# A change to a kernel

A Trainium2 kernel in raw Bass. Each change is traced through the code before it is run; then its result is given, and at the end why.

## The inputs

From the reference program:

~~~python
D_MODEL = 1024
BATCH = 1
SEQ = 256
DEPTH = 2
CHUNK = 64
N_A_LAYERS = DEPTH // 2
N_B_LAYERS = DEPTH - N_A_LAYERS
MIX_WIDTH = D_MODEL
MEM_TOKENS = 256
MEM_HEADS = 4
MEM_WIDTH = D_MODEL // 4
MEM_HEAD_DIM = MEM_WIDTH // MEM_HEADS
A_WIDTH = MIX_WIDTH - MEM_WIDTH
A_HEADS = 4
A_HEAD_DIM = A_WIDTH // A_HEADS
A_CONV = 4
B_HEAD_DIM = 64
B_HEADS = A_WIDTH // B_HEAD_DIM
B_WIDTH = B_HEADS * B_HEAD_DIM
BAND_CHUNKS = 9
BAND = BAND_CHUNKS * CHUNK
KV_PAD = BAND - CHUNK
MAX_REL = 128
REL_SIZE = MAX_REL + CHUNK
D_FF = ((8 * D_MODEL // 3 + 127) // 128) * 128
FFN_CONV = 3
A_IN = 4 * A_WIDTH + 2 * A_HEADS + MEM_WIDTH
B_IN = B_WIDTH + MEM_WIDTH
EPS = 1e-6
GRID_W = 64
CTX_LEN = 256
NA_HEADS = 8
NA_HEAD_DIM = 64
NA_WIDTH = NA_HEADS * NA_HEAD_DIM
NA_KH = 8
NA_KW = 16
HG_HEADS = 4
HG_KEY_DIM = 128
HG_VAL_DIM = 128
HG_KEY = HG_HEADS * HG_KEY_DIM
HG_VAL = HG_HEADS * HG_VAL_DIM
HG_CHUNK = 32
D_FF_2 = 2816
CONV_W = 3
N_EVEN = (DEPTH + 1) // 2
N_ODD = DEPTH // 2
def setup_inputs(seed=0):
    out = dict(first_inputs(seed))
    for name, value in second_inputs(seed + 1).items():
        if name != "x":
            out[name + "_2"] = value
    return out
def setup_inputs(seed=0):
    import zlib
    import numpy as np
    out = dict(_drawn_inputs(seed))
    spreads = {}
    factors = {'a_conv_b': 6.293,
     'ffn_conv_b': 3.687,
     'norm_mix_w_2': 4.556,
     'norm_ffn_w_2': 5.873,
     'na_rpb_2': 8.0,
     'hg_lb_logits_2': 8.0,
     'hg_norm_w_2': 8.0,
     'od_conv_b_2': 64.0,
     'ffn_conv_b_2': 8.0,
     'final_norm_w_2': 8.228}
    for name, (base, spread) in spreads.items():
        noise = np.random.default_rng([zlib.crc32(name.encode()), seed]).standard_normal(out[name].shape)
        drawn = base * np.exp(spread * noise) if base else spread * noise
        out[name] = __import__('jax').numpy.asarray(drawn.astype(out[name].dtype))
    for name, factor in factors.items():
        out[name] = (out[name] * factor).astype(out[name].dtype)
    return out
~~~

## The kernel

This version passes the check below. Parts that the changes do not touch are left out, as marked.

~~~python
import concourse.bass as bass
from concourse import mybir
from contextlib import ExitStack
FP = mybir.dt.float32
FR = mybir.dt.float32r
U32 = mybir.dt.uint32
ACT = mybir.ActivationFunctionType
ALU = mybir.AluOpType
AXX = mybir.AxisListType.X
P = 128
D = 1024
KB = D // P
T = 256
# ... lines 14 to 54 left out
        self.unit, self.kind, self.half, self.src = unit, kind, half, src
        self.number, self.banked = number, banked
def plan():
    jobs, unit, number, banked, last, ada, seen, split = {}, 0, 0, 0, [], {}, 0, [0]
# ... lines 59 to 71 left out
        jobs[name] = out
# ... lines 73 to 78 left out
JOBS, NU, LAST, ADA, SPLIT = plan()
# ... lines 80 to 111 left out
def build(nc, io, out):
    JN = JOBS
    with ExitStack() as ctx:
        def sb(name, shape, dt=FP):
            return ctx.enter_context(nc.sbuf_tensor(name, shape, dt))
# ... lines 117 to 123 left out
        h_hi = sb("h_hi", [P, KB, 512], FR)
        h_lo = sb("h_lo", [P, KB, 512], FR)
        mix_hi = sb("mix_hi", [P, KB, T], FR)
        mix_lo = sb("mix_lo", [P, KB, T], FR)
        hd_hi = sb("hd_hi", [P, 2, T], FR)
        hd_lo = sb("hd_lo", [P, 2, T], FR)
        vec = sb("vec", [P, NVEC])
        con = sb("con", [P, NCON])
        ones = sb("ones", [P, P])
        gw = sb("gw", [P, KB, 8])
        lb = sb("lb", [P, 4, 2, HGH])
# ... lines 135 to 140 stand in the diff
        arena = sb("arena", [P, arena_floats])
        def area(at, *shape):
            n = 1
            for s in shape:
                n *= s
            assert at + n <= arena_floats, (at, n)
            a = arena[:, at:at + n]
            if len(shape) == 1:
                return a
            if len(shape) == 2:
                return a.rearrange("p (a b) -> p a b", b=shape[1])
            return a.rearrange("p (a b c) -> p a b c", b=shape[1], c=shape[2])
# ... lines 153 to 180 left out
        g_tm = area(12416, 2, 8)
        g_col = area(12432, 2, 4)
        m_sel = area(12440, 4, P)
# ... lines 184 to 189 stand in the diff
        bqm = area(6656, 2, T)
        band = area(7168, BH, 384)
        ctxx = area(0, KB, T)
# ... lines 193 to 214 left out
        def vc(name, c=0, n=1):
            at = VECS[name][0] + c
            return vec[:, at:at + n]
# ... lines 218 to 225 left out
        Dn = [psum(f"D{i}") for i in range(4)]
# ... lines 227 to 241 left out
        T_B = memory_tiles(1, bqm, (b_p, b_t), "b_qm") + \
# ... lines 243 to 251 left out
        WIDE = ([Dn[0], Dn[1], L[1]], [Dn[2], Dn[3]], [N0[:, 0:T], L[0][:, 0:T]])
        ld = {n: sem(f"ld_{n}") for n in ("x", "mem", "vec", "con", "gate", "ctx", "band", "nbias", "hcons")}
# ... lines 254 to 256 left out
        job_done, job_evac = sem("job_done"), sem("job_evac")
        out_done = sem("out_done")
# ... lines 259 to 265 stand in the diff
            "at_sc", "at_max", "at_exp", "at_nrm", "at_tp", "at_pt", "at_o", "bias_ready", "hgf_sig", "hgq_silu",
# ... lines 267 to 273 stand in the diff
        def evacuated(name):
            j = JOBS[name][0]
            return j.banked
        def stored(name):
            return JOBS[name][-1].banked + 1
        def used(v):
            return raw_used[v % RING], v // RING + 1
        def finished(name):
            return JOBS[name][-1].number + 1
        block = ctx.enter_context(nc.Block())
        @block.sync
        def _(sp):
# ... lines 286 to 296 left out
            for k in range(KB):
                sp.wait_ge(R["t_done"], KB * N_FINAL + k + 1)
# ... lines 299 to 301 left out
        def _(gp):
            def windows(ap, pattern):
                return bass.AP(tensor=ap.tensor, offset=ap.offset, ap=pattern)
            nc.gpsimd.memset(ones[:], 1.0).then_inc(R["ones_set"], 1)
# ... lines 306 to 311 left out
            gp.wait_ge(R["rs_done"], 3)
# ... lines 313 to 320 left out
            gp.wait_ge(R["h_lo_done"], KB * 7)
            gp.dma_start(t[:].rearrange("p k n -> p (k n)")[:, 0:1536], io["hcons"]).then_inc(ld["hcons"], 16)
            gp.wait_ge(R["mix_lo_done"], MIX["hg"])
            gp.dma_start(nbias, io["nax"]).then_inc(ld["nbias"], 16)
        @block.scalar
        def _(act):
            A = nc.scalar
            made, stats, applied, copied = [0], [0], [0], [0]
            def hi(v):
# ... lines 330 to 332 left out
                A.activation(whi[v % RING][:], raw[v % RING][:], ACT.Copy).then_inc(unit_hi, 1)
            def rows_out():
                name, j = MODS[copied[0]]
                act.wait_ge(*used(j.unit))
                if copied[0]:
                    act.wait_ge(R["ada_turned"], copied[0])
                A.activation(ada_row[:], m_rows, ACT.Copy).then_inc(R["ada_out"], 1)
                copied[0] += 1
            def upto(v):
                while made[0] <= min(v, NU - 1):
                    if made[0] not in ADA_UNITS:
                        hi(made[0])
                    made[0] += 1
            def jobs(name, after=None):
                for n, j in enumerate(JOBS[name]):
                    upto(j.unit + 2)
                    if after:
                        act.wait_ge(job_evac, j.banked + 1)
                        after(n, j)
            def square(src, i):
                A.activation(sq[:, 2 * i:2 * i + 2, :], src[:, 2 * i:2 * i + 2, :], ACT.Square) \
                    .then_inc(R["sq_done"], 1)
            def root():
                stats[0] += 1
                act.wait_ge(R["rv_done"], stats[0])
                A.activation(rs[:], var[:], ACT.Sqrt).then_inc(R["rs_done"], 1)
            def stat(src, ready):
                for i in range(4):
                    act.wait_ge(*ready(i))
                    square(src, i)
                root()
            def apply(shift=None, col=0, before=None):
                base = KB * applied[0]
                applied[0] += 1
                if before:
                    act.wait_ge(job_done, before)
                for k in range(KB):
                    act.wait_ge(R["t_done"], base + k + 1)
                    dst = h_hi[:, k, col:col + T]
                    if shift is None:
                        A.activation(dst, t[:, k, :], ACT.Copy).then_inc(R["h_hi_done"], 1)
                    else:
# ... lines 375 to 380 stand in the diff
                for i in range(n + 5):
                    if i < n:
# ... lines 383 to 386 left out
                        A.activation(a["p"][g % 3][:, 0:a["w"]], SB_[g % len(SB_)][:, 0:a["w"]], ACT.Exp,
# ... lines 388 to 407 left out
                    if kind == 1 and j in after:
                        act.wait_ge(job_evac, j.banked + 1)
                        after[j]()
            def ffn(name, f, func):
                j0, u0, b0 = JOBS[name][0].number, JOBS[name][0].unit, JOBS[name][0].banked
                def wh(r, i):
                    s = (u0 + r) % RING
                    act.wait_ge(raw_full[s], i * 16 + 16 * ((u0 + r) // RING + 1))
                    act.wait_ge(job_done, i * 3 + (j0 + r - RING + 1))
                    A.activation(whi[s][:], raw[s][:], ACT.Copy).then_inc(unit_hi, 1)
                def gate(i):
                    act.wait_ge(job_evac, i * 2 + (b0 + 1))
                    A.activation(f_s, f_y, func).then_inc(R["ffn_act"], 1)
                def hidden(i, down):
                    act.wait_ge(job_evac, i * 2 + (b0 + 2))
                    if down is not None:
                        act.wait_ge(job_done, down)
                    A.activation(hd_hi[:], f_h, ACT.Copy).then_inc(R["hdh_done"], 1)
                upto(u0 + 2)
                gate(0)
                upto(u0 + 3)
                hidden(0, None)
                upto(u0 + 4)
                gate(1)
                upto(u0 + 5)
                upto(u0 + 6)
                hidden(1, j0 + 5)
                with act.Fori(2, NI - 1) as i:
                    wh(1, i)
                    gate(i)
                    wh(2, i)
                    wh(3, i)
                    hidden(i, i * 3 + (j0 + 2))
                made[0] = u0 + 3 * (NI - 1) + 1
                i = NI - 1
                upto(u0 + 3 * i + 1)
                gate(i)
                upto(u0 + 3 * i + 2)
                upto(u0 + 3 * i + 3)
                hidden(i, i * 3 + (j0 + 2))
                upto(u0 + 3 * i + 4)
# ... lines 449 to 454 left out
            A.activation(h_hi[:, :, T:512], t[:], ACT.Copy).then_inc(R["ctx_hi"], 1)
# ... lines 456 to 460 left out
            A.activation(sc[:].rearrange("p k n -> p (k n)"), vc("cc", 0, 16), ACT.Silu).then_inc(R["cc_ready"], 1)
# ... lines 462 to 465 left out
            def q_silu(n, j):
                dst = (aq if n < 3 else ak)[:, 2 * (n % 3):2 * (n % 3) + 2, :]
                A.activation(dst, m_y[n % 2], ACT.Silu).then_inc(R["q_silu"], 1)
            def o_sig(n, j):
                dst = ao[:, 2 * n:2 * n + 2, :]
                A.activation(dst, dst, ACT.Sigmoid).then_inc(R["o_sig"], 1)
# ... lines 472 to 474 left out
            A.activation(g_row[0:4, 2, :], g_row[0:4, 2, :], ACT.Exp).then_inc(R["gate_e"], 1)
            act.wait_ge(R["gate_e"], 1)
            A.activation(g_row[0:4, 2, :], g_row[0:4, 2, :], ACT.Ln, bias=1.0).then_inc(R["gate_l"], 1)
            jobs("a_qk", lambda n, j: q_silu(n + 2, j))
            act.wait_ge(R["row_ready"], 1)
            A.activation(g_row[0:4, 5, :], g_row[0:4, 5, :], ACT.Exp, scale=-1.0).then_inc(R["em_exp"], 1)
            def output_gate(n):
                j = JOBS["a_o"][n]
                act.wait_ge(job_evac, j.banked + 1)
# ... lines 484 to 486 left out
            for h in range(MH + 1):
                if h < MH:
# ... lines 489 to 491 left out
                    A.activation(m_e, m_arg, ACT.Exp).then_inc(R["ml_e"], 1)
# ... lines 493 to 495 left out
                if h:
# ... lines 497 to 500 left out
                    A.activation(m_sq[:, 0, :], Dn[2][:, 0:T], ACT.Square).then_inc(R["ml_sq"], 1)
# ... lines 502 to 509 left out
            upto(JOBS["mv1"][0].unit)
            act.wait_ge(R["ml_rv"], MH)
            A.activation(m_v, m_v, ACT.Sqrt).then_inc(R["ml_rs"], 1)
            for i in range(2):
                act.wait_ge(R["ml_h"], 4 * i + 4)
                A.activation(mix_hi[:, 3 * i:3 * i + 3, :], m_hm[:, 3 * i:3 * i + 3, :], ACT.Copy) \
# ... lines 516 to 542 stand in the diff
            def silu(a):
                A.activation(a, a, ACT.Silu).then_inc(R["hgq_silu"], 1)
            def of(name, half=0):
                act.wait_ge(job_evac, JOBS[name][half].banked + 1)
# ... lines 547 to 551 left out
            A.activation(lb[:, 0:2], lb[:, 0:2], ACT.Exp).then_inc(R["lb_exp"], 1)
            for e in range(2 * HGH + 2):
                s = e % 2
                if e < 2 * HGH:
                    act.wait_ge(R["hg_fg"], e + 1)
                    A.activation(s_b[s], s_fg[s], ACT.Ln).then_inc(R["hg_g"], 1)
                if 0 < e <= 2 * HGH:
# ... lines 559 to 561 left out
                    A.activation(s_kt.rearrange("p a b -> p (a b)"), Dn[1][:], ACT.Copy).then_inc(R["hg_kdt"], 1)
                    rows_out()
                if e < 2 * HGH:
# ... lines 565 to 567 left out
                    A.activation(s_q[s], s_b[s][:, 0:T], ACT.Exp).then_inc(R["hg_e"], 1)
                    A.activation(s_k[s], s_b[s][:, 0:T], ACT.Exp, scale=-1.0).then_inc(R["hg_e"], 1)
                    ends = s_b[s][:, CH - 1:T:CH] if s == 0 else s_b[s][:, 0:T:CH]
                    A.activation(s_dec[s][:], ends, ACT.Exp).then_inc(R["hg_e"], 1)
                    act.wait_ge(R["hg_bd"], e + 1)
                    A.activation(s_bd[s], s_bd[s], ACT.Exp).then_inc(R["hg_e"], 1)
# ... lines 574 to 595 left out
                if e >= 2 and e % 2 == 0:
                    h = e // 2 - 1
                    act.wait_ge(R["hg_o"], e)
                    A.activation(hf[1][:, h, 0:T], N0[:, 0:T], ACT.Copy).then_inc(R["hg_sq"], 1)
                    A.activation(hf[0][:, h, 0:T], N0[:, 0:T], ACT.Square).then_inc(R["hg_sq"], 1)
                if e >= 3 and e % 2 == 1:
                    h = (e - 3) // 2
                    act.wait_ge(R["hg_rv"], h + 1)
                    A.activation(rs[:], var[:], ACT.Sqrt).then_inc(R["hg_rs"], 1)
# ... lines 605 to 618 left out
            def o_round(n, j):
                if n % 2:
                    act.wait_ge(R["od_h"], n // 2 + 1)
                    A.activation(mix_hi[:, n - 1:n + 1, :], ocv, ACT.Copy).then_inc(R["mix_hi_done"], 1)
# ... lines 623 to 629 left out
        def _(dve):
            V = nc.vector
            steps, made, stats, applied, rounded = [0], [0], [0], [0], [0]
            def step(ins):
                ins.then_inc(dve_step, 1)
                steps[0] = steps[0] + 1
            def sync():
                dve.wait_ge(dve_step, steps[0])
# ... lines 638 to 641 left out
            def upto(v):
                while made[0] <= min(v, NU - 1):
                    if made[0] not in ADA_UNITS:
                        lo(made[0])
                    made[0] += 1
            def bank(j):
                return L[j.banked % 2]
            def jobs(name, evac, after={}):
                for n, j in enumerate(JOBS[name]):
                    upto(j.unit + 2)
                    dve.wait_ge(job_done, j.number + 1)
                    evac(n, j, bank(j)).then_inc(job_evac, 1)
                    if n in after:
                        after[n]()
            def pair(ap):
                return ap.rearrange("p (a b) -> p a b", b=T)
            def stat(dim=D):
                dve.wait_ge(R["ss_done"], stats[0] + 1)
                stats[0] += 1
                step(V.tensor_scalar(var[:], N0[:, 0:T], 1.0 / dim, EPS, ALU.mult, ALU.add))
                sync()
                V.reciprocal(var[:], var[:]).then_inc(R["rv_done"], 1)
            def apply(g, src=None, dst=None, shift=None, col=0, before=None, to_h=True):
                src = x if src is None else src
                dst = t if dst is None else dst
                dve.wait_ge(R["rs_done"], stats[0])
                if before:
                    dve.wait_ge(job_done, before)
                for k in range(KB + 1):
                    if k < KB:
                        V.scalar_tensor_tensor(dst[:, k, :], src[:, k, :], g(k), rs[:], ALU.mult, ALU.mult) \
                            .then_inc(R["t_done"], 1)
                    if to_h and k:
                        q = k - 1
                        dve.wait_ge(R["h_hi_done"], rounded[0] + q + 1)
                        a, b = h_lo[:, q, col:col + T], h_hi[:, q, col:col + T].bitcast(FP)
                        if shift is None:
                            V.tensor_tensor(a, t[:, q, :], b, ALU.subtract).then_inc(R["h_lo_done"], 1)
                        else:
                            V.scalar_tensor_tensor(a, t[:, q, :], shift(q), b, ALU.add, ALU.subtract) \
                                .then_inc(R["h_lo_done"], 1)
# ... lines 683 to 688 stand in the diff
                        if n == 0:
                            ins = V.tensor_scalar(y[:, c, :], src[:, c, :], w(c), bias(c), ALU.mult, ALU.add)
                        else:
                            a, b = (0, T - o) if o > 0 else (-o, T)
                            d = y[:, c, o:T] if o > 0 else y[:, c, 0:T + o]
                            ins = V.scalar_tensor_tensor(d, src[:, c, a:b], w(c), d, ALU.mult, ALU.add)
                        if n == len(taps) - 1 and c == 1:
                            return ins
                        step(ins)
                    sync()
            def attention(tl, t0, g0, mixbase, banks, beside={}, evac=None, after={}):
                n = len(tl)
                SB_, PT_, OB = banks
                for i in range(n + 4):
# ... lines 703 to 714 left out
                    if i >= 4 and (i - 4) % 4 == 3:
# ... lines 716 to 718 left out
                        V.tensor_tensor(mix_lo[:, m, :], OB[(g0 + gg) % 2], mix_hi[:, m, :].bitcast(FP),
                                        ALU.subtract).then_inc(R["mix_lo_done"], 1)
                    kind, j = beside.get(i - 1, (None, None))
                    if kind == 0:
                        upto(j.unit + 2)
                    elif kind == 1:
                        dve.wait_ge(job_done, j.number + 1)
# ... lines 726 to 732 stand in the diff
                        return V.tensor_tensor(dst, dst, pair(b[:]), ALU.add)
# ... lines 734 to 741 stand in the diff
                def wl(r, i):
                    s = (u0 + r) % RING
                    dve.wait_ge(unit_hi, i * 3 + (SPLIT[u0] + r + 1))
                    V.tensor_tensor(wlo[s][:], raw[s][:], whi[s][:].bitcast(FP), ALU.subtract).then_inc(raw_used[s], 1)
                def tap(i, n):
                    def col(c):
                        o = i * 8 + (at + 4 * c + n)
                        return vec[:, o:o + 1] if isinstance(i, int) else vec[:, bass.ds(o, 1)]
# ... lines 750 to 757 stand in the diff
                    V.tensor_tensor(f_h, f_s, pair(u_bank[:]), ALU.mult).then_inc(job_evac, 1)
                def hidden(i):
# ... lines 760 to 765 stand in the diff
                hidden(0)
                upto(u0 + 4)
                convolve(1, j0 + 2)
                upto(u0 + 5)
                multiply(1, j0 + 3)
# ... lines 771 to 777 stand in the diff
                    convolve(i, i * 3 + (j0 - 1))
                    wl(2, i)
# ... lines 780 to 782 left out
                steps[0] = n0 + per * (NI - 3)
# ... lines 784 to 792 left out
                for n in range(4):
                    if n < 3:
                        dve.wait_ge(R["down_done"], 3 * f + n + 1)
                    else:
# ... lines 797 to 803 stand in the diff
                            ins = V.scalar_tensor_tensor(dst, Dn[n][:, c * T:c * T + T], gate(2 * n + c), dst,
                                                         ALU.mult, ALU.add)
                            if c:
# ... lines 807 to 812 stand in the diff
                .then_inc(R["ctx_lo"], 1)
            upto(1)
# ... lines 815 to 817 left out
            stat()
            apply(lambda k: vc("mix_g", k))
            jobs("mv0", to_mkv(0, 1))
            def qk_conv(n, j, b):
                if n >= 2:
                    dve.wait_ge(R["q_silu"], n - 1)
# ... lines 824 to 886 left out
            def numerator(h):
# ... lines 888 to 890 left out
                dve.wait_ge(R["o_sig"], min(h + 1, 3))
# ... lines 892 to 930 left out
            upto(JOBS["mv1"][0].unit)
            for i in range(2):
                b3 = slice(3 * i, 3 * i + 3)
                dve.wait_ge(R["ml_h"], 4 * i + 4)
                dve.wait_ge(R["mix_hi_done"], MIX["memA"] + i + 1)
                V.tensor_tensor(mix_lo[:, b3, :], m_hm[:, b3, :], mix_hi[:, b3, :].bitcast(FP), ALU.subtract) \
# ... lines 937 to 957 stand in the diff
                V.memset(band[64:128, :, P + 192:P + 256], NEG).then_inc(R["bias_ready"], 1)
            stores = {}
            for n in range(3):
                if n:
                    stores[JOBS[f"kv_k{n}"][0]] = store_k(n)
                stores[JOBS[f"kv_v{n}"][0]] = store_v(n)
# ... lines 964 to 973 stand in the diff
                step(V.tensor_tensor(mod[:, layer, :, :], m_cols[:, 48 * layer:48 * layer + 48, :], bias, ALU.add))
                sync()
                for n, (slot, blk, c, name, at) in enumerate(gains):
                    ins = V.scalar_tensor_tensor(gain[:, slot, :], mod[:, layer, blk:blk + KB, c], 1.0,
                                                 vc(name, at, KB), ALU.add, ALU.mult)
                    if n == len(gains) - 1:
                        ins.then_inc(R["mod_ready"], 1)
                    else:
                        step(ins)
                dve.wait_ge(R["mod_ready"], layer + 1)
# ... lines 984 to 989 left out
            dve.wait_ge(R["h_lo_done"], rounded[0])
# ... lines 991 to 999 left out
            V.tensor_tensor(lb[:, 1], lg[:, 1], lb[:, 2], ALU.subtract).then_inc(R["lb_in"], 1)
# ... lines 1001 to 1014 left out
            def values(h):
                if h == 2:
                    dve.wait_ge(job_evac, JOBS["e_hi1"][0].banked + 1)
# ... lines 1018 to 1021 left out
            def forget(e):
                h, d = e // 2, e % 2
                dve.wait_ge(R["hgf_sig"], 4 * (h // 2) + 2 * d + h % 2 + 1)
                V.tensor_scalar(s_fg[d], hf[d][:, h, :], lb[:, 3, d, h:h + 1], lb[:, 2, d, h:h + 1],
                                ALU.mult, ALU.add).then_inc(R["hg_fg"], 1)
# ... lines 1027 to 1032 left out
            def decays(e):
                d = e % 2
                dve.wait_ge(R["hg_g"], e + 1)
                order = (lambda ap: ap[:, ::-1]) if d else (lambda ap: ap)
# ... lines 1037 to 1138 left out
            def short_conv(n):
                dve.wait_ge(job_evac, JOBS["o_cu"][2 * n + 1].banked + 1)
                at = VECS["od_conv"][0] + 8 * n
                if n:
                    dve.wait_ge(R["mix_lo_done"], MIX["na"] + n)
# ... lines 1144 to 1147 left out
                dve.wait_ge(R["mix_hi_done"], MIX["na"] + n + 1)
                V.tensor_tensor(mix_lo[:, 2 * n:2 * n + 2, :], ocv, mix_hi[:, 2 * n:2 * n + 2, :].bitcast(FP),
                                ALU.subtract).then_inc(R["mix_lo_done"], 1)
            for n, j in enumerate(JOBS["o_cu"]):
                upto(j.unit + 2)
                dve.wait_ge(job_done, j.number + 1)
                c_or_u(n, j, bank(j)).then_inc(job_evac, 1)
                dve.wait_ge(job_evac, j.banked + 1)
# ... lines 1156 to 1161 left out
            stat()
            apply(lambda k: vc("fin_w2", k), to_h=False)
        @block.tensor
        def _(pe):
            mm = nc.tensor.matmul
            stats, h_in = [0], [0]
            def mm3(dst, w, h, start, stop):
# ... lines 1169 to 1175 stand in the diff
                c0, cw = {"lat": (0, T), "lat2": (T, T), "mix": (0, T), "ctx": (T, T), "both": (0, 512)}[j.src]
                if 0 in parts:
                    pe.wait_ge(*used(j.unit))
                    if j.banked >= 2:
                        pe.wait_ge(job_evac, j.banked - 1)
                b = L[j.banked % 2]
                halves = (0,) if j.kind == "fm2" else parts
                def product(part, k, start, stop):
                    if j.kind in ("fm", "ffn"):
                        dst = b[:, part * T:part * T + T]
                        W = [q[:, k, part * P:part * P + P] for q in w]
                        H = [q[:, k, c0:c0 + cw] for q in rows]
                    elif j.kind == "fm2":
                        dst = b[:]
                        W = [q[:, k, j.half * P:j.half * P + P] for q in w]
                        H = [q[:, k, :] for q in rows]
                    else:
                        dst = b[:, part * 256:part * 256 + 256]
                        at = (c0 if j.kind == "tm" else j.half * T) + part * P
                        W = [q[:, k, at:at + P] for q in rows]
                        H = [q[:, k, :] for q in w]
                    return mm3(dst, W, H, start, stop)
                if first:
                    for n, k in enumerate(order):
                        if h_base is not None:
                            pe.wait_ge(R["h_lo_done"], h_base + k + 1)
                        if mixed is not None:
# ... lines 1203 to 1217 stand in the diff
                        after[n]()
            def turn(n):
                pe.wait_ge(R["ada_out"], n + 1)
                for c in range(2):
                    ins = mm(m_cols[:, 2 * n + c, :], ada_row[:, c * P:c * P + P], cn("fold"), start=True, stop=True)
                ins.then_inc(R["ada_turned"], 1)
            def modulate(n, first=False):
# ... lines 1225 to 1234 left out
            def sums(i):
                pe.wait_ge(R["sq_done"], 4 * stats[0] + i + 1)
                for k in (2 * i, 2 * i + 1):
                    ins = mm(N0[:, 0:T], ones[:, 0:P], sq[:, k, :], start=k == 0, stop=k == KB - 1)
                if i == 3:
                    ins.then_inc(R["ss_done"], 1)
                    stats[0] += 1
# ... lines 1242 to 1253 stand in the diff
                wide = banks is WIDE
                for i in range(n + 3):
                    if i < n:
# ... lines 1257 to 1259 left out
                        if a["needs"]:
                            pe.wait_ge(job_evac, stored(a["needs"]))
# ... lines 1262 to 1284 left out
                    if i >= 3:
# ... lines 1286 to 1291 left out
                        dst = OB[(g0 + gg) % 2][pr:pr + 64, c:c + P]
                        for kb, v in enumerate(a["v"]):
# ... lines 1294 to 1300 stand in the diff
                    s = (u0 + r) % RING
                    pe.wait_ge(raw_used[s], i + ((u0 + r) // RING + 1))
                    pe.wait_ge(job_evac, i * 2 + (b0 + which - 1))
                    b = L[(b0 + which) % 2]
                    w = [q[s][:].rearrange("p (k n) -> p k n", n=256) for q in (whi, wlo)]
                    for part in range(2):
# ... lines 1307 to 1322 left out
                def last_down():
# ... lines 1324 to 1327 left out
                    for c in range(KB):
                        for kt in range(2):
                            ins = mm3(Dn[c // 2][:, (c % 2) * T:(c % 2) * T + T],
                                      [q[:, kt, c * P:c * P + P] for q in w],
                                      [q[:, kt, :] for q in (hd_hi, hd_lo)], False, kt == 1)
# ... lines 1333 to 1339 stand in the diff
                down(1, 1, first=True)
                with pe.Fori(2, NI - 1) as i:
# ... lines 1342 to 1344 left out
                i = NI - 1
                chunk(-1, i, 0)
# ... lines 1347 to 1353 stand in the diff
            stat()
            jobs("mv0")
            def gate_products():
                pe.wait_ge(ld["gate"], 16)
                for tb in range(2):
                    for k in range(KB):
                        ins = mm(M0[:, 8 * tb:8 * tb + 8], t[:, k, tb * P:tb * P + P], gw[:, k, :],
# ... lines 1361 to 1396 left out
            pe.wait_ge(R["q_silu"], 6)
            pe.wait_ge(R["cc_ready"], 1)
            pe.wait_ge(R["rows_clear"], 1)
            pe.wait_ge(R["mix_lo_done"], MIX["memA"])
            scores(0)
            job(JOBS["a_o"][1])
            for h in range(MH):
# ... lines 1404 to 1412 left out
                weighted(Dn[3][:, 0:T], lambda s: ones[:, 0:P]).then_inc(R["ml_num"], 1)
                if h < 2:
                    job(JOBS["a_o"][2], parts=(h,))
                pe.wait_ge(R["ml_sq"], 2 * h + 2)
                mm(N0[:, 0:T], ones[:, 0:P], m_sq[:, 0, :], start=True, stop=False)
                mm(N0[:, 0:T], ones[hp, 0:P], m_sq[hp, 1, :], start=False, stop=True).then_inc(R["ml_ss"], 1)
                modulate(2 * h, h == 0)
                modulate(2 * h + 1)
# ... lines 1421 to 1434 stand in the diff
            pe.wait_ge(R["mod_ready"], 1)
            jobs("e_ff0", fresh=True)
# ... lines 1437 to 1439 left out
            pe.wait_ge(job_evac, stored("e_hi0"))
            def head_sums(h):
                pe.wait_ge(R["hg_sq"], 2 * h + 2)
                mm(N0[:, T:512], ones[:, 0:P], hf[0][:, h, 0:T], start=True, stop=True).then_inc(R["hg_ss"], 1)
            for e in range(2 * HGH):
# ... lines 1445 to 1459 left out
                if e == 4:
                    pe.wait_ge(job_evac, stored("e_hi1"))
# ... lines 1462 to 1487 left out
            pe.wait_ge(R["mix_lo_done"], MIX["hg"])
            pe.wait_ge(job_evac, evacuated("e_out"))
# ... lines 1490 to 1497 left out
def kernel(**inputs):
# ... lines 1499 to 1502 left out
    def rows(m):
        return np.ascontiguousarray(m.T.reshape(KB, P, -1).transpose(1, 0, 2))
# ... lines 1505 to 1547 left out
    parts = {
# ... lines 1549 to 1582 left out
    row, col = (1 - i // 64)[:, None, None] + np.arange(6)[None, :, None], (63 - c[:, None, None]) + cc[None]
# ... lines 1584 to 1600 left out
~~~

## The check

Each version is built for the chip and then run in the instruction-level simulator with its race detector on. The run must end, and the outputs must be finite and agree with the reference within bounds. A version can fail by a data race, a semaphore race, a deadlock, NaN or inf, wrong values, a read of memory that it has not written, or a refusal by the build. The simulator fills memory that was never written with NaN and refuses most reads of bytes that still belong to an earlier tile.

## Change 1, to the kernel above

~~~diff
--- before.py
+++ after.py
@@ -135,6 +135,7 @@
         rs = sb("rs", [P, T])
         var = sb("var", [P, T])
         sc = sb("sc", [P, KB, 2])
+        rs_col = sb("rs_col", [P, 2])
         mod = sb("mod", [P, 2, 48, 2])
         gain = sb("gain", [P, 5, KB])
         arena_floats = 14848
@@ -184,6 +185,7 @@
         f_y = area(8704, 2, T)
         f_s = area(9216, 2, T)
         f_h = area(9728, 2, T)
+        f_g = area(10240, 2, T)
         bk = area(2048, 6, T)
         bv = area(3584, 2, 768)
         bq = area(5120, 6, T)
@@ -259,7 +261,7 @@
         dve_step, act_step = sem("dve_step"), sem("act_step")
         R = {n: sem(n) for n in (
             "ones_set", "cc_ready", "rows_clear", "ada_out", "ada_turned", "ctx_hi", "ctx_lo", "sq_done", "ss_done", "rv_done", "rs_done", "t_done",
-            "h_hi_done", "h_lo_done", "x_ready", "mod_ready", "q_silu", "o_sig",
+            "h_hi_done", "h_lo_done", "rs_turn", "x_ready", "mod_ready", "q_silu", "o_sig",
             "gate_tm", "gate_sum", "gate_T", "gate_in", "gate_e", "gate_l", "row_ready", "em_exp", "em_ready",
             "acol_T", "acol_ready", "ml_s", "ml_arg", "ml_e", "ml_mask", "ml_p", "ml_num", "ml_sq", "ml_ss",
             "ml_post", "ml_rv", "ml_rs", "ml_h", "mix_hi_done", "mix_lo_done", "ffn_act", "hdh_done", "hdl_done", "down_done",
@@ -267,7 +269,7 @@
             "lb_in", "lb_exp", "hg_fg", "hg_g", "hg_b", "hg_bd", "hg_e", "hg_kd", "hg_vb", "hg_att", "hg_kdt",
             "hg_am", "hg_u", "hg_st", "hg_o", "hg_sq", "hg_ss", "hg_rv", "hg_rs", "hg_h", "od_h")}
         MIX = {"memA": 2, "ml": 4, "memB": 6, "B": 12, "hg": 16, "na": 20, "od": 24}
-        N_FINAL = 11
+        N_FINAL = 7
         def pieces(h):
             b = 3 * (h // 2)
             return (b, b + 1, 0) if h % 2 == 0 else (b + 2, b + 1, 64)
@@ -375,6 +377,10 @@
                         A.activation(dst, t[:, k, :], ACT.Identity, bias=shift(k)).then_inc(R["h_hi_done"], 1)
             def ffn_parts(n):
                 return lambda i: (R["x_ready"], 4 * n + i + 1)
+            def rows_hi(g, i, col=0):
+                for c in (2 * i, 2 * i + 1):
+                    A.activation(h_hi[:, c, col:col + T], x[:, c, :], ACT.Identity, scale=g(c)) \
+                        .then_inc(R["h_hi_done"], 1)
             def attention(tl, t0, g0, banks, beside={}, after={}):
                 n = len(tl)
                 SB_, PT_, OB = banks
@@ -516,27 +522,35 @@
                     .then_inc(R["mix_hi_done"], 1)
             jobs("mk1")
             jobs("mv1")
-            jobs("a_out", lambda n, j: square(x, n))
+            def a_rows(n, j):
+                square(x, n)
+                rows_hi(lambda k: vc("ffn_g", k), n)
+            jobs("a_out", a_rows)
             root()
-            apply()
             ffn("ffn0", 0, ACT.Silu)
-            stat(x, ffn_parts(0))
-            apply(before=finished("ffn0"))
-            apply(col=T)
+            for i in range(4):
+                act.wait_ge(R["x_ready"], i + 1)
+                square(x, i)
+                rows_hi(lambda k: vc("kv_g", k), i)
+            for i in range(4):
+                rows_hi(lambda k: vc("mix_g", KB + k), i, T)
+            root()
             jobs("kv_k0")
             jobs("b_qm")
             attention(T_B, len(T_A), 2, NARROW, BESIDE_B)
             upto(JOBS["b_out"][0].unit + 1)
-            jobs("b_out", lambda n, j: square(x, n))
+            def b_rows(n, j):
+                square(x, n)
+                rows_hi(lambda k: vc("ffn_g", KB + k), n)
+            jobs("b_out", b_rows)
             root()
-            apply()
             ffn("ffn1", 1, ACT.Silu)
             stat(x, ffn_parts(1))
             applied[0] += 1
             stat(ctxx, lambda i: (ld["ctx"], 16))
             act.wait_ge(R["mod_ready"], 1)
             apply(lambda k: mod[:, 0, k, 1:2], T)
-            stat(x, lambda i: (R["t_done"], KB * 5 + 2 * i + 2))
+            stat(x, lambda i: (R["t_done"], KB * 1 + 2 * i + 2))
             apply(lambda k: mod[:, 0, k, 0:1])
             def f_sig(d, h):
                 A.activation(hf[d][:, h, :], hf[d][:, h, :], ACT.Sigmoid).then_inc(R["hgf_sig"], 1)
@@ -683,6 +697,15 @@
                 applied[0] += 1
                 if to_h:
                     rounded[0] += KB
+            def rows_lo(g, i, col=0):
+                for c in (2 * i, 2 * i + 1):
+                    dve.wait_ge(R["h_hi_done"], rounded[0] + c + 1)
+                    V.scalar_tensor_tensor(h_lo[:, c, col:col + T], x[:, c, :], g(c), h_hi[:, c, col:col + T].bitcast(FP),
+                                           ALU.mult, ALU.subtract).then_inc(R["h_lo_done"], 1)
+                if i == 3:
+                    rounded[0] += KB
+            def over_rows(ap):
+                return ap.unsqueeze(1).to_broadcast([P, 2, T])
             def conv(y, src, taps, bias, offsets):
                 for n, (w, o) in enumerate(zip(taps, offsets)):
                     for c in range(2):
@@ -726,7 +749,10 @@
                         evac[j](bank(j)).then_inc(job_evac, 1)
                     if i in after:
                         after[i]()
-            def residual(name, gate=None):
+            def residual(name, gate=None, g=None):
+                def rows(n):
+                    dve.wait_ge(job_evac, JOBS[name][n].banked + 1)
+                    rows_lo(g, n)
                 def evac(n, j, b):
                     if gate is None:
                         dst = x[:, 2 * n:2 * n + 2, :]
@@ -734,8 +760,10 @@
                     d = [x[:, 2 * n + c, :] for c in range(2)]
                     step(V.scalar_tensor_tensor(d[0], b[:, 0:T], gate(2 * n), d[0], ALU.mult, ALU.add))
                     return V.scalar_tensor_tensor(d[1], b[:, T:512], gate(2 * n + 1), d[1], ALU.mult, ALU.add)
-                jobs(name, evac)
-            def ffn(name, f, offsets, gate=None):
+                jobs(name, evac, {} if g is None else {n: (lambda n=n: rows(n - 1)) for n in range(1, 4)})
+                if g is not None:
+                    rows(3)
+            def ffn(name, f, offsets, gate=None, scaled=True, g=None):
                 j0, u0, b0 = JOBS[name][0].number, JOBS[name][0].unit, JOBS[name][0].banked
                 at = VECS["ffn_conv"][0] + 8 * NI * f
                 g_bank, u_bank = L[b0 % 2], L[(b0 + 1) % 2]
@@ -750,8 +778,13 @@
                     return col
                 def convolve(i, g_job):
                     dve.wait_ge(job_done, g_job + 1)
-                    conv(f_y, pair(g_bank[:]), [tap(i, n) for n in range(3)], tap(i, 3), offsets) \
-                        .then_inc(job_evac, 1)
+                    if scaled:
+                        conv(f_y, pair(g_bank[:]), [tap(i, n) for n in range(3)], tap(i, 3), offsets) \
+                            .then_inc(job_evac, 1)
+                    else:
+                        step(V.tensor_tensor(f_g, pair(g_bank[:]), over_rows(rs[:]), ALU.mult))
+                        sync()
+                        conv(f_y, f_g, [tap(i, n) for n in range(3)], tap(i, 3), offsets).then_inc(job_evac, 1)
                 def multiply(i, u_job):
                     dve.wait_ge(job_done, u_job + 1)
                     dve.wait_ge(R["ffn_act"], i + (f * NI + 1))
@@ -760,6 +793,9 @@
                     dve.wait_ge(R["hdh_done"], i + (f * NI + 1))
                     V.tensor_tensor(hd_lo[:], f_h, hd_hi[:].bitcast(FP), ALU.subtract).then_inc(R["hdl_done"], 1)
                 upto(u0 + 2)
+                if not scaled:
+                    stat()
+                    dve.wait_ge(R["rs_done"], stats[0])
                 convolve(0, j0)
                 upto(u0 + 3)
                 multiply(0, j0 + 1)
@@ -771,7 +807,7 @@
                 upto(u0 + 6)
                 hidden(1)
                 n0 = steps[0]
-                per = 5
+                per = 5 if scaled else 6
                 with dve.Fori(2, NI - 1) as i:
                     steps[0] = (i - 2) * per + n0
                     wl(1, i)
@@ -797,7 +833,13 @@
                         dve.wait_ge(job_done, finished(name))
                     if gate is None:
                         dst = x[:, 2 * n:2 * n + 2, :]
-                        V.tensor_tensor(dst, dst, pair(Dn[n][:]), ALU.add).then_inc(R["x_ready"], 1)
+                        part = f_y if n % 2 else f_g
+                        step(V.tensor_tensor(part, pair(Dn[n][:]), over_rows(rs[:]), ALU.mult))
+                        sync()
+                        V.tensor_tensor(dst, dst, part, ALU.add).then_inc(R["x_ready"], 1)
+                        if g is not None and n:
+                            dve.wait_ge(R["x_ready"], 4 * f + n)
+                            rows_lo(g, n - 1)
                     else:
                         for c in range(2):
                             dst = x[:, 2 * n + c, :]
@@ -807,6 +849,9 @@
                                 ins.then_inc(R["x_ready"], 1)
                             else:
                                 step(ins)
+                if g is not None:
+                    dve.wait_ge(R["x_ready"], 4 * f + 4)
+                    rows_lo(g, 3)
             CAUSAL3, CENTRED3 = (0, 1, 2), (0, 1, -1)
             dve.wait_ge(R["ctx_hi"], 1)
             V.tensor_tensor(h_lo[:, :, T:512], t[:], h_hi[:, :, T:512].bitcast(FP), ALU.subtract) \
@@ -937,21 +982,28 @@
                     .then_inc(R["mix_lo_done"], 1)
             jobs("mk1", to_mkv(1, 0))
             jobs("mv1", to_mkv(1, 1))
-            residual("a_out")
+            residual("a_out", g=lambda k: vc("ffn_g", k))
+            ffn("ffn0", 0, CAUSAL3, scaled=False, g=lambda k: vc("kv_g", k))
+            for i in range(4):
+                rows_lo(lambda k: vc("mix_g", KB + k), i, T)
+            upto(JOBS["kv_v0"][0].unit)
             stat()
-            apply(lambda k: vc("ffn_g", k))
-            ffn("ffn0", 0, CAUSAL3)
-            stat()
-            apply(lambda k: vc("kv_g", k), before=finished("ffn0"))
-            apply(lambda k: vc("mix_g", KB + k), col=T)
+            dve.wait_ge(R["rs_done"], stats[0])
             def store_k(n):
-                return lambda b: V.tensor_copy(bk[:, 2 * n:2 * n + 2, :], pair(b[:]))
+                return lambda b: V.tensor_tensor(bk[:, 2 * n:2 * n + 2, :], pair(b[:]), over_rows(rs[:]), ALU.mult)
             def store_v(n):
-                return lambda b: V.tensor_copy(bv[:, :, 256 * n:256 * n + 256], pair(b[:]))
+                def run(b):
+                    step(V.tensor_scalar(bv[:, 0, 256 * n:256 * n + 256], b[:, 0:T], rs_col[:, 0:1], None, ALU.mult))
+                    return V.tensor_scalar(bv[:, 1, 256 * n:256 * n + 256], b[:, T:512], rs_col[:, 1:2], None, ALU.mult)
+                return run
             def store_q(n):
-                return lambda b: V.tensor_scalar(bq[:, 2 * n:2 * n + 2, :], pair(b[:]), 0.125, None, ALU.mult)
+                return lambda b: V.scalar_tensor_tensor(bq[:, 2 * n:2 * n + 2, :], pair(b[:]), 0.125, over_rows(rs[:]),
+                                                        ALU.mult, ALU.mult)
             jobs("kv_k0", lambda n, j, b: store_k(0)(b))
-            jobs("b_qm", lambda n, j, b: V.tensor_scalar(bqm, pair(b[:]), 0.125, None, ALU.mult))
+            jobs("b_qm", lambda n, j, b: V.scalar_tensor_tensor(bqm, pair(b[:]), 0.125, over_rows(rs[:]), ALU.mult, ALU.mult))
+            dve.wait_ge(R["rs_turn"], 1)
+            step(V.tensor_copy(rs_col[:], Dn[2][:, 0:2]))
+            sync()
             def mask_band():
                 dve.wait_ge(ld["band"], 16 * 2 * BH)
                 V.memset(band[64:128, :, 64:128], NEG).then_inc(R["bias_ready"], 1)
@@ -964,10 +1016,8 @@
                 stores[JOBS[f"b_q{n}"][0]] = store_q(n)
             attention(T_B, len(T_A), 2, MIX["ml"], NARROW, BESIDE_B, stores, {5: mask_band})
             upto(JOBS["b_out"][0].unit + 1)
-            residual("b_out")
-            stat()
-            apply(lambda k: vc("ffn_g", KB + k))
-            ffn("ffn1", 1, CAUSAL3)
+            residual("b_out", g=lambda k: vc("ffn_g", KB + k))
+            ffn("ffn1", 1, CAUSAL3, scaled=False)
             def modulation(layer, gains):
                 dve.wait_ge(R["ada_turned"], 24 * (layer + 1))
                 bias = vc("ada_b", 48 * layer, 48).unsqueeze(2).to_broadcast([P, 48, 2])
@@ -1169,7 +1219,7 @@
                 for n, (a, b) in enumerate(((0, 0), (0, 1), (1, 0))):
                     ins = mm(dst, w[a], h[b], start=start and n == 0, stop=stop and n == 2, skip_group_check=True)
                 return ins
-            def job(j, first=False, h_base=None, mixed=None, parts=(0, 1), order=range(KB)):
+            def job(j, first=False, h_base=None, mixed=None, parts=(0, 1), order=range(KB), mid=None):
                 s = j.unit % RING
                 w = [r[s][:].rearrange("p (k n) -> p k n", n=256) for r in (whi, wlo)]
                 rows = (mix_hi, mix_lo) if j.src == "mix" else (h_hi, h_lo)
@@ -1203,15 +1253,17 @@
                             pe.wait_ge(R["mix_lo_done"], mixed(k))
                         for part in halves:
                             ins = product(part, k, n == 0 and part == 0, n == KB - 1)
+                        if mid and n == 5:
+                            mid()
                 else:
                     for part in halves:
                         for k in range(KB):
                             ins = product(part, k, k == 0, k == KB - 1)
                 if 1 in parts:
                     ins.then_inc(job_done, 1)
-            def jobs(name, fresh=False, after={}, mixed=None, order=range(KB)):
+            def jobs(name, fresh=False, after={}, mixed=None, order=range(KB), mid=None):
                 for n, j in enumerate(JOBS[name]):
-                    job(j, n == 0 and (fresh or mixed is not None), h_in[0] if fresh else None, mixed, order=order)
+                    job(j, n == 0 and (fresh or mixed is not None), h_in[0] if fresh else None, mixed, order=order, mid=mid)
                     if n == 0 and fresh:
                         h_in[0] += KB
                     if n in after:
@@ -1242,12 +1294,15 @@
             def stat():
                 for i in range(4):
                     sums(i)
-            def residual(name, mixed, order=range(KB)):
+            def last_sums():
+                sums(2)
+                sums(3)
+            def residual(name, mixed, order=range(KB), late=False):
                 if name == "e_out":
                     pe.wait_ge(R["mix_lo_done"], MIX["na"])
                 jobs(name, after={1: lambda: sums(0), 2: lambda: sums(1)}, mixed=mixed, order=order)
-                sums(2)
-                sums(3)
+                if not late:
+                    last_sums()
             def attention(tl, t0, g0, mixbase, banks, beside={}, after={}):
                 n = len(tl)
                 SB_, PT_, OB = banks
@@ -1294,7 +1349,7 @@
                             ins = mm(dst, v, a["t"][g % 2][:, kb * P:kb * P + P], start=kb == 0,
                                      stop=kb == len(a["v"]) - 1)
                         ins.then_inc(R["at_o"], 1)
-            def ffn(name, f):
+            def ffn(name, f, mid=None, sums_behind=True):
                 jl = JOBS[name]
                 j0, u0, b0 = jl[0].number, jl[0].unit, jl[0].banked
                 def chunk(r, i, which):
@@ -1333,7 +1388,7 @@
                         if c % 2 and c < KB - 1:
                             ins.then_inc(R["down_done"], 1)
                     ins.then_inc(job_done, 1)
-                job(jl[0], True, h_in[0])
+                job(jl[0], True, h_in[0], mid=mid)
                 h_in[0] += KB
                 for j in jl[1:4]:
                     job(j)
@@ -1347,7 +1402,8 @@
                 chunk(0, i, 1)
                 down(1, i)
                 last_down()
-                stat()
+                if sums_behind:
+                    stat()
             pe.wait_ge(R["ctx_lo"], 1)
             jobs("mk0")
             pe.wait_ge(R["ones_set"], 1)
@@ -1421,14 +1477,18 @@
             turn(7)
             jobs("mk1")
             jobs("mv1")
-            residual("a_out", lambda k: MIX["memA"] + (k // 3 + 1 if k < 6 else 0), [6, 7, 0, 1, 2, 3, 4, 5])
-            ffn("ffn0", 0)
-            jobs("kv_k0", fresh=True)
+            residual("a_out", lambda k: MIX["memA"] + (k // 3 + 1 if k < 6 else 0), [6, 7, 0, 1, 2, 3, 4, 5], late=True)
+            ffn("ffn0", 0, last_sums, sums_behind=False)
+            jobs("kv_k0", fresh=True, mid=stat)
             jobs("b_qm", fresh=True)
+            pe.wait_ge(R["rs_done"], stats[0])
+            for tb in range(2):
+                ins = mm(Dn[2][:, tb:tb + 1], rs[0:1, tb * P:tb * P + P], ones[0:1, 0:1], start=True, stop=True)
+            ins.then_inc(R["rs_turn"], 1)
             attention(T_B, len(T_A), 2, MIX["ml"], NARROW, BESIDE_B)
             turn(23)
-            residual("b_out", lambda k: MIX["memB"] + (k + 1 if k < 6 else 0), [6, 7, 0, 1, 2, 3, 4, 5])
-            ffn("ffn1", 1)
+            residual("b_out", lambda k: MIX["memB"] + (k + 1 if k < 6 else 0), [6, 7, 0, 1, 2, 3, 4, 5], late=True)
+            ffn("ffn1", 1, last_sums)
             stat()
             stat()
             h_in[0] += KB
~~~

### Trace

1. The diff, in order.
- New `rs_col` [P,2] in SBUF. New `f_g` at arena 10240..10751, inside the later `band` (from 7168).
- New semaphore `rs_turn`. `N_FINAL` goes from 11 to 7.
- ACT: `rows_hi` writes h_hi straight from x. `a_rows` and `b_rows` pair `square` with `rows_hi`. Four `apply()` calls go. The x_ready loop, eight more `rows_hi` and `root()` stand before kv_k0. The t_done base goes from KB*5 to KB*1.
- DVE: `rows_lo` and `over_rows` are new. `residual(g=)` adds trailing rows. `ffn(scaled=False)` takes `stat()` inside, multiplies g by rs into f_g, uses `per` 6, and scales the down product. k, v, q and qm are scaled at the stores. `upto(kv_v0 unit)` stands before `stat()`, and `rs_col` is copied from Dn[2].
- PE: `mid` is called after the sixth k. Sums 2 and 3 are late. There are two turning matmuls into Dn[2].

2. Counts of h and t. The removed applies are ffn0, kv, mix and ffn1, which is four, so 11-4=7 agrees with `N_FINAL`. The earlier apply base list was mix_g 0, four removed, x at 5. Now x is at 1, which matches KB*1. h_lo_done gets KB from each of mix_g, ffn0, kv, mix T, ffn1, ctx and x, so GpSimd's `KB * 7` is still met at the same round.

3. Algebra. The gate is g·rs before the convolution. u stays unscaled, and the down product is multiplied by rs per token before the add. rs is a per-column factor, so it passes through the hidden sum. The result is right as long as rs stays unchanged until the last add. The next `root()` waits for a DVE `stat()` that comes after those adds, so rs holds.

4. Dynamic loop steps. `conv` has 3 taps × 2 halves, and the last is returned unstepped: 5 steps. The f_g multiply makes 6. `per = 5 if scaled else 6` agrees, as does `n0 + per * (NI - 3)`.

5. Does f_g meet the band DMA? GpSimd has `wait_ge(rs_done, 3)`. The third root follows rv_done 3, which follows the DVE adds of all four x parts that read f_y and f_g. For n=2, f_g is rewritten after the `sync()` of n=1, a step issued behind add 0 on a strict FIFO engine. No overlap appears.

6. Overwriting h_hi during a_out. `a_rows(0)` runs after job_evac of a_out job 0, hence after its job_done. Matmuls complete in program order, so every older reader of h_hi columns 0:T is finished. For kv, x_ready follows down_done, which lies in `last_down` after all chunks. This is closed by `dve.wait_ge(R["down_done"], 3 * f + n + 1)`.

7. PE's late sums in ffn0. `sums(3)` needs sq_done from `a_rows(3)`, which ACT gives once a_out job 3 is evacuated. PE's first ffn0 job needs h_lo up to k=5 before that, and DVE's `rows(2)` and `rows(3)` supply it. ss_done is reached if the weights for unit u0 are ready. ACT and DVE made that unit during a_out by `upto(j.unit + 2)`.

8. Where does DVE's `stat()` now stand relative to weight splitting? In `ffn`:
`upto(u0 + 2)`
`if not scaled: stat(); dve.wait_ge(R["rs_done"], stats[0])`.
Before the change, `stat()` and `apply` ran ahead of `ffn`, so `upto(u0 + 2)` came after rv_done. Now it comes first. What does lo(u0+2) need? The body of `lo` is in left-out lines, but it forms raw minus whi, and its looped twin `wl` shows the wait on `unit_hi` ahead of the subtract. So DVE stops until ACT has made hi(u0+2).

9. When does ACT make hi(u0+2)? With the last a_out job on unit u0-1, `jobs("a_out", a_rows)` calls `upto(j.unit + 2)` up to u0+1 and no further. Then comes `root()`: `act.wait_ge(R["rv_done"], stats[0])` with value 2. Only after it does `ffn("ffn0", ...)` reach its own `upto(u0 + 2)`. An ADA unit between a_out and u0 would only leave ACT further behind. Neither `a_rows`, `square`, `rows_hi` nor `root` makes a unit.

10. The cycle. ACT waits at rv_done 2. Only DVE's second `stat()` raises it, and that stands behind lo(u0+2). DVE waits for a unit_hi count that only ACT's hi(u0+2) raises, behind `root()`. Could another engine raise either? unit_hi is raised by ACT's conversions and rv_done by DVE's reciprocal. PE goes through job u0 and the sums, then waits at job_evac for the ffn jobs. All three stop on every schedule.

11. The same shape before kv_k0. ACT's last printed ffn `upto` is u0+3·(NI-1)+4. D_FF is 2816, so NI=11 in chunks of 256, giving u0+34. The ffn has 33 units, so kv_k0 is u0+33 and b_qm, run next by all engines, u0+34. kv_v0 is thus at least u0+35. DVE's `upto(JOBS["kv_v0"][0].unit)` stands before its third `stat()`, while ACT reaches u0+35 in `jobs("kv_k0")` behind `root()`. Lines 449 to 454 are left out, so this second cycle is less firm. ffn1 repeats the cycle of step 10.

12. Turning rs. lhsT is rs[0:1,128 columns], rhs is ones[0:1,0:1], and the output is [128,1] in Dn[2]: legal shapes. The second `start=True` clears bits, not data, so column 0 stays. `rs_turn` orders the DVE copy. Whether NARROW's score banks include Dn[2] is in left-out lines.

13. Operands. Each new DVE instruction has at most one PSUM tensor, with any other tensor in SBUF. `scalar_tensor_tensor` in `rows_lo` reads x and h_hi from partition 0. These are legal.

14. Weighing. The data order and the algebra hold in the printed lines. The position of `stat()` behind `upto(u0 + 2)` closes a wait cycle between ACT and DVE at ffn0, before any output exists, on every schedule. It rests on u0 directly following a_out's units and on `lo` waiting like `wl`. The forecast is a hang.

Verdict before the run: it deadlocks (chance of passing: 17 in 100).

### Result

The version deadlocked.

~~~text
DeadlockException: Deadlock detected!
simulate(): machine quiescent with 9 timeline(s) still parked — deadlock:
  Core 0: ACT waits for DVE, DVE waits for ACT.
  The program has branches, so an instruction said to be still to come may never run.
  Core 0: ACT is stuck at I-397 (Activation, kernel.py:360): rv_done (Sem130) is 1 and must be >= 2. DVE I-2059 (Reciprocal, kernel.py:677) would add 1, but comes 2 instructions after I-2055, where DVE is stuck; 9 more instructions would add to it.
  Core 0: DVE is stuck at I-2055 (TensorTensor, kernel.py:654): unit_hi (Sem115) is 23 and must be >= 24. ACT I-400 (Activation, kernel.py:335) would add 1, but comes 2 instructions after I-397, where ACT is stuck; 95 more instructions would add to it.
  Core 0: PE is stuck at I-5464 (EventSemaphore, just before kernel.py:1220): raw_used1 (Sem113) is 10 and must be >= 11. DVE I-2055 (TensorTensor, kernel.py:654) would add 1, but DVE is stuck at it; 45 more instructions would add to it.
  Core 0: PL is stuck at I-124 (DMACopy, kernel.py:318): rs_done (Sem131) is 1 and must be >= 3. ACT I-397 (Activation, kernel.py:360) would add 1, but ACT is stuck at it; 9 more instructions would add to it.
  Core 0: SP is stuck at I-12025 (FusedRegOps, just before kernel.py:294): raw_used1 (Sem113) is 10 and must be >= 11. PE I-6435 (Matmult, kerne
~~~

## Trying a fix

Steps 8 to 10 found it: ACT is in root() with rv_done 1 of 2, DVE in upto with unit_hi 23 of 24. A repair must put DVE's stat() first, as before. Step 11's second cycle is mended too; PE's mid=stat needs only kv_k0's unit.

~~~diff
--- before.py
+++ after.py
@@ -793,8 +793,8 @@
                     dve.wait_ge(R["hdh_done"], i + (f * NI + 1))
                     V.tensor_tensor(hd_lo[:], f_h, hd_hi[:].bitcast(FP), ALU.subtract).then_inc(R["hdl_done"], 1)
-                upto(u0 + 2)
                 if not scaled:
                     stat()
                     dve.wait_ge(R["rs_done"], stats[0])
+                upto(u0 + 2)
                 convolve(0, j0)
                 upto(u0 + 3)
@@ -987,5 +987,5 @@
             for i in range(4):
                 rows_lo(lambda k: vc("mix_g", KB + k), i, T)
-            upto(JOBS["kv_v0"][0].unit)
+            upto(JOBS["kv_k0"][0].unit)
             stat()
             dve.wait_ge(R["rs_done"], stats[0])
~~~

DVE now reaches its reciprocal with only unit u0+1 split, which ACT has converted before root(), and PE's late sums need only unit u0. Before kv_k0, ACT has converted up to u0+34, which likely covers kv_k0's unit. The counts of steps and semaphores do not change. The remaining risk is a fault that the hang hid, such as a reuse of Dn[2] or of the bytes of f_g in left-out lines. Chance of passing: 77 in 100.

The patched version passed the check.

The pass confirms that the first hunk removes the cycle at ffn0; the shared `ffn` covers ffn1 too. The word "must" before the patch is too strict: ACT making unit u0+2 ahead of `root()` would also break that cycle if its waits are like those in `wh`. The patched version was not run on a chip. No run tested the kv_k0 hunk alone, and its reach rests on a guess at left-out unit numbers, as the forecast's "likely" admits. The sums stay inside PE's jobs. DVE gives up splitting u0+2 and kv_v0's unit before `stat()`.

## Why change 1 failed

Each stream runs in order, so two waits lock when every instruction that could satisfy either one stands behind the other wait; the code and the message bear this out. Before the change, DVE's reciprocal came ahead of the unit that ACT converts only behind `root()`. A chip would hang too, since the Trainium skill's page "Debugging Trainium Hangs" lists an unsatisfiable set of semaphore waits as a cause.

The trace in hindsight. The forecast was right, and steps 8 to 10 decided it with the real cause.

Step 10, "then waits at job_evac for the ffn jobs", is false. PE waits at raw_used1 for 11 at 10, because `pe.wait_ge(*used(j.unit))` precedes the job_evac wait; the job is likely ffn0's third.

Step 7, "DVE's `rows(2)` and `rows(3)` supply it", is false. k=0 to 5 come from rows 0, 1 and 2, while rows(3) writes 6 and 7.

Step 1, "eight more `rows_hi`", is false: after the x_ready loop there are four calls, eight activations.

Step 8 guessed the body of `lo`; I-2055 confirms its unit_hi wait. Step 11's later cycles were shown by no run: the patched version mends both places, but neither was reached with its fault in place. Step 12's doubt about Dn[2] is left in the patched version, which met no fault there.

To carry over. When a statistics handshake between two engines moves past a shared weight-splitting call, compare for each engine the last unit made before its wait with the last unit that the other engine needs before it can signal.
